# A change to a kernel

A Trainium2 kernel in raw Bass. Each change is traced through the code before it is run; then its result is given, and at the end why.

## The inputs

From the reference program:

~~~python
D_MODEL = 1024
BATCH = 1
SEQ = 256
DEPTH = 2
N_A = DEPTH // 2
N_B = DEPTH - N_A
D_FF = 2816
D_RNN = 1280
N_GATE_BLOCKS = 5
GATE_BW = D_RNN // N_GATE_BLOCKS
CONV_WIDTH = 4
LRU_C = 8.0
N_HEADS = 16
HEAD_DIM = D_MODEL // N_HEADS
DILATION_PAIRS = ((128, 1), (512, 4), (2048, 16))
N_GROUPS = len(DILATION_PAIRS)
DEEPNORM_ALPHA = float((2 * DEPTH) ** 0.25)
DEEPNORM_BETA = float((8 * DEPTH) ** -0.25)
LN_EPS = 1e-5
NEG_INF = -1e30
N_META = 16
CHUNK = 128
PAD = (-N_META) % CHUNK
RET_HEADS = 4
RET_DK = 48
RET_DV = 96
RET_QK = RET_HEADS * RET_DK
RET_W = RET_HEADS * RET_DV
POOL_WINDOWS = (2, 4, 8, 16)
POOL_GROUP = 64
POOL_W = len(POOL_WINDOWS) * POOL_GROUP
FOX_HEADS = 6
FOX_DH = 64
FOX_W = FOX_HEADS * FOX_DH
D_MIX = RET_W + POOL_W + FOX_W
IN_SPLITS = (RET_QK, RET_QK, RET_W, RET_W, POOL_W, FOX_W, FOX_W, FOX_W, FOX_HEADS)
D_IN = sum(IN_SPLITS)
D_FF_2 = -(-8 * D_MODEL // (3 * 256)) * 256
ROPE_BASE = 10000.0
NEG_INF_2 = -1e30
def setup_inputs(seed=0):
    out = dict(first_inputs(seed))
    for name, value in second_inputs(seed + 1).items():
        if name != "x":
            out[name + "_2"] = value
    return out
def setup_inputs(seed=0):
    import zlib
    import numpy as np
    out = dict(_drawn_inputs(seed))
    spreads = {}
    factors = {'rg_conv_b': 5.294,
     'rg_gate_b': 8.0,
     'ln_emb_g_2': 5.212,
     'ln_emb_b_2': 5.05,
     'ret_gn_g_2': 8.0,
     'ln1_g_2': 3.87,
     'ln1_b_2': 3.765,
     'ln2_g_2': 4.111,
     'ln2_b_2': 3.903}
    for name, (base, spread) in spreads.items():
        noise = np.random.default_rng([zlib.crc32(name.encode()), seed]).standard_normal(out[name].shape)
        drawn = base * np.exp(spread * noise) if base else spread * noise
        out[name] = __import__('jax').numpy.asarray(drawn.astype(out[name].dtype))
    for name, factor in factors.items():
        out[name] = (out[name] * factor).astype(out[name].dtype)
    return out
~~~

## The kernel

This version passes the check below. Parts that the changes do not touch are left out, as marked.

~~~python
import numpy as np
import concourse.bass as bass
from concourse import mybir
P = 128
D = 1024
KD = D // P
SEQ = 256
META = 16
TOK = SEQ + META
FF = 2816
KF = FF // P
HALF_F = KF // 2
# ... lines 13 to 31 left out
SLOTS = 4
AHEAD = 2
# ... lines 34 to 50 left out
N_PAR = C_BF + LAYERS_2
# ... lines 52 to 61 left out
class Stage:
    def __init__(self, name, chunks, tiles, units):
        self.name, self.chunks, self.tiles, self.units = name, chunks, tiles, units
        self.cols = tiles * P
        self.n0 = self.u0 = 0
def plan():
# ... lines 68 to 76 left out
    for st in s:
        st.n0, st.u0 = n, u
        n += st.chunks
        u += st.units
    for a, b in zip(s, s[1:]):
        a.next = b
    s[-1].next = None
    return s
def build(nc, x_in, meta_in, par_in, con_in, bias_in, con2_in, poolw_in, weights, out):
# ... lines 86 to 88 left out
    stages = plan()
    by_name = {st.name: st for st in stages}
# ... lines 91 to 114 left out
    con = place("con", [3 * P])
    ident, ones_d, ones_head = con[:, 0:P], con[:, P:2 * P], con[:, 2 * P:3 * P]
    par = place("par", [N_PAR])
    ab = place("ab", [N_LN * KD])
    eps = place("eps", [1])
# ... lines 120 to 124 left out
    spare = place("spare", [1])
# ... lines 126 to 167 left out
    w_a = place("w_a", [2, POOL_PAD + TOK])
    w_b = place("w_b", [2, POOL_PAD + TOK])
    std4 = place("std4", [TOK])
    cursor[0] = hhi_at + 10 * TOK * 4
    s_fox = place("s_fox", [2, FOX_SCORES])
    pT_fox = place("pT_fox", [2, KEYS_ALL])
    dg_fox = place("dg_fox", [2, 3, P])
    nmax_f = place("nmax_f", [2, 3])
    den_f = place("den_f", [2, 3])
    rden_f = place("rden_f", [2, 3])
    assert cursor[0] <= hlo_at
    cursor[0] = hlo_at + 10 * TOK * 4
    rot_in = place("rot_in", [4, TOK])
    rot = place("rot", [4, TOK])
    rtmp = place("rtmp", [2, TOK])
    sqh = place("sqh", [2, TOK])
    assert cursor[0] <= hlo_at + KF * TOK * 4
    psum = nc.psum_tensor("psum", [P, 8, 512], fp32)
    ps = psum.__enter__()
    sems = []
    def sem(name):
# ... lines 189 to 194 stand in the diff
    raw_landed = [sem(f"raw_landed{i}") for i in range(SLOTS)]
    w_hi_done = sem("w_hi_done")
    w_lo_done = sem("w_lo_done")
    chunk_used = sem("chunk_used")
    acc_free = sem("acc_free")
    x_hi_done = sem("x_hi_done")
    x_ready = sem("x_ready")
    ax_done = sem("ax_done")
    gate_done = sem("gate_done")
    h_hi_done = sem("h_hi_done")
    h_ready = sem("h_ready")
    mean_done = sem("mean_done")
    shift_done = sem("shift_done")
    shifted = sem("shifted")
    ax_shifted = sem("ax_shifted")
    xc_done = sem("xc_done")
    sums_done = sem("sums_done")
    stat_done = sem("stat_done")
    msq_done = sem("msq_done")
    sq_done = sem("sq_done")
    var_ready = sem("var_ready")
# ... lines 216 to 223 left out
    par_done = sem("par_done")
# ... lines 225 to 277 left out
    def steps(eng, count, body, start=0, done=0):
        full = (count - AHEAD) // SLOTS
        for s in range(SLOTS * done, SLOTS * start):
            body(s // SLOTS, s % SLOTS)
        if full - start > 1:
            with eng.Fori(start, full) as i:
                for j in range(SLOTS):
                    body(i, j)
        else:
            full = start
        for s in range(SLOTS * full, count):
            body(s // SLOTS, s % SLOTS)
    def at(st, i, j):
        return SLOTS * i + (st.n0 + j), (st.n0 + j) % SLOTS, i + (st.n0 + j) // SLOTS
    def ahead(st, i, j):
        cols = st.cols
        if isinstance(i, int) and SLOTS * i + j + AHEAD >= st.chunks:
            if st.next is None:
                return None
            cols = st.next.cols
        return *at(st, i, j + AHEAD), cols
    norms = [("out0", SEQ, "x"), ("rg_out", SEQ, "x"), ("out1", SEQ, "x"), ("out2", SEQ, "x"),
             ("o", SEQ, "x"), ("out3", SEQ, "y"), ("emb", TOK, "x"), ("mixo0", TOK, "x"),
             ("out4", TOK, "x"), ("mixo1", SEQ, "x"), ("out5", SEQ, "y")]
    norm_no = {name: n for n, (name, _, _) in enumerate(norms)}
    version, versions = {"start": 0}, 1
    for name, _, kind in norms:
        if kind == "x":
            version[name] = versions
            versions += 1
    tok0 = lambda T: TOK - T
    x_of = {}
    now = "start"
    for st in stages:
        x_of[st.name] = version[now]
        if st.name in norm_no:
            now = st.name if st.name in version else "emb"
    tokens = {st.name: SEQ if st.n0 < by_name["mix0"].n0 or st.n0 > by_name["mix1"].n0 else TOK for st in stages}
# ... lines 316 to 329 stand in the diff
                sp.wait_ge(w_lo_done, n - SLOTS + 1)
            sp.dma_start(raw[slot][:, 0:st.cols], weights[st.name][SLOTS * i + j]).then_inc(raw_landed[slot], 16)
        for st in stages:
            start = 0
# ... lines 334 to 339 stand in the diff
                sp.wait_ge(h_ready, KF + KR)
                sp.dma_start(dist[:, :], bias_in).then_inc(bias_landed, 16)
            if st.name == "out3":
                sp.wait_ge(at_ready, PAIRS)
                sp.dma_start(con2[:, :], con2_in).then_inc(con2_landed, 16)
                sp.dma_start(poolw[:, :, :, ], poolw_in).then_inc(con2_landed, 16)
            full = st.chunks // SLOTS
            if full - start > 1:
                with sp.Fori(start, full) as i:
                    for j in range(SLOTS):
                        load(st, i, j)
            else:
                full = start
            for s in range(SLOTS * full, st.chunks):
                load(st, s // SLOTS, s % SLOTS)
        for k in range(KD):
            sp.wait_ge(y_done, KD + k + 1)
            sp.dma_start(out[:, k, :], r[:, k, META:TOK]).then_inc(out_landed, 16)
        sp.wait_ge(out_landed, 16 * KD)
    @block.tensor
    def _(pe):
        def products(slot, tile, hi, lo, bank, T, start, stop):
            w = slice(tile * P, (tile + 1) * P)
# ... lines 363 to 375 left out
        def first_two(st):
            T = tokens[st.name]
            for j in range(2):
                pe.wait_ge(w_lo_done, st.n0 + j + 1)
            for k in range(KD):
                pe.wait_ge(x_ready, KD * x_of[st.name] + k + 1)
                for j in range(2):
                    last = products((st.n0 + j) % SLOTS, k, *x_tile(k, T), j, T, k == 0, k == KD - 1)
                    if k == KD - 1:
                        last.then_inc(chunk_used, 1)
        def all_from_x(st, behind):
            pe.wait_ge(acc_free, st.u0)
            first_two(st)
            for j in range(2, SLOTS):
                from_x(st, 0, j, j, behind(0, j))
            steps(pe, st.chunks, lambda i, j: from_x(st, i, j, j, behind(i, j)), start=1, done=1)
        def from_h(st, i, j, tiles, ready=None):
            T = tokens[st.name]
            t = slice(h_at(st), h_at(st) + T)
            n, slot, _ = at(st, i, j)
            pe.wait_ge(acc_free, SLOTS * i + (st.u0 + j - 3))
            pe.wait_ge(w_lo_done, n + 1)
            for k in range(tiles):
                if ready and j == 0 and isinstance(i, int) and i == 0:
                    ready(k)
                last = products(slot, k, h_hi[:, k, t], h_lo[:, k, t], j, T, k == 0, k == tiles - 1)
            last.then_inc(chunk_used, 1)
            shift(st, i, j)
# ... lines 404 to 409 stand in the diff
            st = by_name[f"in{f}"]
            all_from_x(st, lambda i, j: 2 * i + (st.u0 + j // 2 - 1))
            so = by_name[f"out{f}"]
            T = tokens[so.name]
            pe.wait_ge(acc_free, so.u0)
            def half(i, j):
                n, slot, _ = at(so, i, j)
                if j % 2 == 0:
                    pe.wait_ge(acc_free, 2 * i + (so.u0 + j // 2 - 1))
                pe.wait_ge(w_lo_done, n + 1)
                for t in range(HALF_F):
                    k = (j % 2) * HALF_F + t
                    if t == 0 or k >= KF - 2:
                        pe.wait_ge(h_ready, h_base[f] + (HALF_F if k == 0 else KF - 2 if t == 0 else k + 1))
                    last = products(slot, t, h_hi[:, k, 0:T], h_lo[:, k, 0:T], j // 2, T, k == 0, k == KF - 1)
                last.then_inc(chunk_used, 1)
                shift(so, i, j)
            steps(pe, so.chunks, half, start=1)
        def layer_norm(name):
            n = norm_no[name]
            T = norms[n][1]
            t = slice(tok0(T), TOK)
# ... lines 432 to 441 left out
            if name == "emb":
# ... lines 443 to 452 left out
            else:
# ... lines 454 to 457 left out
                pe.wait_ge(acc_free, by_name[name].u0 + by_name[name].units)
# ... lines 459 to 468 left out
        def recurrent():
            st = by_name["rg_u"]
            all_from_x(st, lambda i, j: SLOTS * i + (st.u0 + j - 3))
            sg = by_name["rg_gate"]
# ... lines 473 to 482 left out
            sy = by_name["rg_y"]
            pe.wait_ge(acc_free, sy.u0)
            steps(pe, sy.chunks, lambda i, j: from_x(sy, i, j, j, SLOTS * i + (sy.u0 + j - 3)))
            so = by_name["rg_out"]
            pe.wait_ge(acc_free, so.u0)
            steps(pe, so.chunks, lambda i, j: from_h(so, i, j, KR, ready=lambda k: pe.wait_ge(h_ready, KF + k + 1)))
        def keys_values():
            st = by_name["kv"]
# ... lines 491 to 497 left out
        def attention():
            st = by_name["q"]
# ... lines 500 to 506 left out
            def scores(a):
                hp, rows = a // 2, slice(HD * (a % 2), HD * (a % 2 + 1))
# ... lines 509 to 528 left out
            def values(a):
# ... lines 530 to 534 left out
                col = slice(HD * a, HD * (a + 1))
# ... lines 536 to 556 left out
            so = by_name["o"]
            steps(pe, so.chunks, lambda i, j: from_h(so, i, j, KD, ready=lambda k: pe.wait_ge(at_ready, k + 1)))
        def hybrid(l):
            st = by_name[f"mix{l}"]
# ... lines 561 to 568 left out
            def token_tiles(t):
                return slice(t * P, min((t + 1) * P, TOK))
            def fox_scores(h):
                rows = slice(HD * (h % 2), HD * (h % 2 + 1))
# ... lines 573 to 577 left out
                for q, (bank, c, n) in enumerate(((2, 0, P), (2, P, 2 * P), (3, 0, TOK))):
                    o = ps[0:P if q < 2 else META, bank, c:c + n]
                    nc.tensor.matmul(o, qf[rows, h // 2, token_tiles(q)], kf[rows, h // 2, 0:n], start=True, stop=False)
                    sel = con2[LOGIT_ROW:LOGIT_ROW + FOX_HEADS, B_SEL + h * P:B_SEL + h * P + (P if q < 2 else META)]
                    last = nc.tensor.matmul(o, sel, frow[LOGIT_ROW:LOGIT_ROW + FOX_HEADS, 1, 0:n], start=False, stop=True)
                last.then_inc(scored, 1)
            def fox_transposed(h):
# ... lines 585 to 587 left out
                for k in range(3):
                    for q in range(k, 3):
                        m = P if q < 2 else META
                        kn = P if k < 2 else META
# ... lines 592 to 595 left out
            def by_values(o, v, col, weights_t):
                for k in range(3):
                    kn = P if k < 2 else META
# ... lines 599 to 601 left out
            def fox_values(h):
# ... lines 603 to 607 left out
                by_values(o, vf_tok, slice(HD * h, HD * (h + 1)), pT_fox[:, h % 2, :]).then_inc(pv_done, 1)
            def transposes(src, tiles, dst_bank):
                for t in range(3):
                    for m in range(tiles):
                        last = nc.tensor.transpose(ps[0:P if t < 2 else META, dst_bank[t][0], dst_bank[t][1] + m * P:dst_bank[t][1] + (m + 1) * P],
# ... lines 613 to 634 left out
            def ret_scores(h):
                n = RET_HEADS * l + h
                rows = slice(32 * h, 32 * h + 32)
                if h >= 2:
                    pe.wait_ge(ret_d, n - 1)
                for k in range(3):
                    kn = P if k < 2 else META
                    o = ps[0:kn, 3 + h % 2, KEY_AT[k]:KEY_AT[k] + KEY_COLS[k]]
                    for half in range(2):
                        last = nc.tensor.matmul(o, rot[rows, 2 + half, token_tiles(k)], rot[rows, half, k * P:TOK],
                                                start=half == 0, stop=half == 1)
                last.then_inc(ret_s, 1)
            def ret_values(h):
# ... lines 648 to 651 left out
                by_values(acc(out_bank[h], 512), vr_tok, slice(P * h, P * (h + 1)), s_fox[:, h % 2, 0:KEYS_ALL]).then_inc(ret_o, 1)
# ... lines 653 to 659 left out
            pe.wait_ge(vt2_copied, 4 * l + 4)
            for m in range(2):
                last = nc.tensor.matmul(acc((2, 5)[m], TOK), poolw[:, l, m, :], w_b[:, m, POOL_PAD:], start=True, stop=True)
            last.then_inc(pool_mm, 1)
            for h in range(RET_HEADS):
                n = RET_HEADS * l + h
                pe.wait_ge(ret_osb, n + 1)
                nc.tensor.matmul(acc(out_bank[h], TOK), ones_head, osb[:, h, :], start=True, stop=True).then_inc(ret_mean, 1)
            for h in range(RET_HEADS):
                n = RET_HEADS * l + h
                pe.wait_ge(ret_sq, n + 1)
                last = nc.tensor.matmul(ps[0:RET_HEADS, 3, 0:TOK], con2[:, B_HEAD + RET_HEADS * h:B_HEAD + RET_HEADS * (h + 1)],
                                        sqh[:, h % 2, :], start=h == 0, stop=h == RET_HEADS - 1)
                last.then_inc(ret_var, 1)
            pe.wait_ge(ret_rstd, l + 1)
            for h in range(RET_HEADS):
                nc.tensor.matmul(acc(out_bank[h], TOK), con2[0:RET_HEADS, B_EXP + h * P:B_EXP + (h + 1) * P],
                                 std4[0:RET_HEADS, :], start=True, stop=True).then_inc(ret_bc, 1)
            so = by_name[f"mixo{l}"]
            def mixed(k):
                if k < RET_HEADS:
                    pe.wait_ge(ret_ready, RET_HEADS * l + k + 1)
# ... lines 682 to 688 stand in the diff
        layer_norm("rg_out")
        ffn(1)
        layer_norm("out1")
        keys_values()
        ffn(2)
        layer_norm("out2")
        attention()
        layer_norm("o")
        ffn(3)
        layer_norm("out3")
        layer_norm("emb")
        for l in range(LAYERS_2):
            hybrid(l)
            layer_norm(f"mixo{l}")
            ffn(4 + l)
            layer_norm(f"out{4 + l}")
    @block.scalar
    def _(act):
        own = [0]
        def link(ins):
            own[0] += 1
            ins.then_inc(act_step, 1)
            act.wait_ge(act_step, own[0])
        def round_chunk(n, slot, rnd, cols):
            act.wait_ge(raw_landed[slot], 16 * rnd + 16)
            if not isinstance(n, int) or n >= SLOTS:
# ... lines 715 to 734 stand in the diff
            def step(i, j):
                round_ahead(st, i, j)
                if j % 2 == 0:
                    p = 2 * i + j // 2
# ... lines 739 to 749 stand in the diff
            T = tokens[st.name]
            t = slice(tok0(T), TOK)
            if isinstance(i, int) and i + j == 0:
                return
            if isinstance(i, int) and i + j == 1:
                act.wait_ge(shifted, shifts_before(st) + 1)
                nc.scalar.activation(sq[:, 0, t], r[:, 0, t], ACT.Square).then_inc(sq_done, 1)
            act.wait_ge(acc_free, i + (st.u0 + j + 1))
            nc.scalar.activation(sq[:, i + j, t], r[:, i + j, t], ACT.Square).then_inc(sq_done, 1)
# ... lines 759 to 764 stand in the diff
            n = norm_no[name]
# ... lines 766 to 776 stand in the diff
                if kind == "x":
                    nc.scalar.activation(x_hi[:, k, t], r[:, k, t], ACT.Identity, bias=b(k)).then_inc(x_hi_done, 1)
                else:
                    nc.scalar.activation(r[:, k, t], r[:, k, t], ACT.Identity, bias=b(k)).then_inc(y_done, 1)
            if name == "out3":
                for k in range(KD):
                    act.wait_ge(shifted, n + 1 + k + 1)
                    nc.scalar.activation(sq[:, k, :], r[:, k, :], ACT.Square).then_inc(sq_done, 1)
            if kind == "x":
                for k in range(KD):
                    nc.scalar.activation(ax[:, k, t], r[:, k, t], ACT.Identity, scale=ALPHA,
                                         bias=ab[:, KD * n + k:KD * n + k + 1]).then_inc(ax_done, 1)
        def recurrent():
            st = by_name["rg_u"]
            col = lambda c, k: par[:, c + k:c + k + 1]
            for s in range(KR):
                round_ahead(st, s // SLOTS, s % SLOTS)
                act.wait_ge(chunk_used, st.n0 + s + 1)
                if s == 0:
                    act.wait_ge(pad_zero, 1)
                if s >= 2:
                    act.wait_ge(conv_done, s - 1)
# ... lines 799 to 802 left out
            sg = by_name["rg_gate"]
            act.wait_ge(spc_done, 1)
            for b in range(GATE_BLOCKS):
                round_ahead(sg, b // SLOTS, b % SLOTS)
                act.wait_ge(chunk_used, sg.n0 + b + 1)
# ... lines 808 to 819 left out
            sy = by_name["rg_y"]
            for s in range(KR):
# ... lines 822 to 824 left out
                act.wait_ge(chunk_used, sy.n0 + s + 1)
# ... lines 826 to 828 left out
            for half in range(2):
                c = slice(5 * half, 5 * half + 5)
                act.wait_ge(v_arg, 5 * half + 5)
                nc.scalar.activation(tnh[:, c, :], tnh[:, c, :], ACT.Sqrt).then_inc(v_root, 1)
            act.wait_ge(acc_free, sy.u0 + KR)
            for half in range(2):
                c = slice(5 * half, 5 * half + 5)
                nc.scalar.activation(ybr[:, c, :], ybr[:, c, :], ACT.Gelu_apprx_tanh).then_inc(gelu_done, 1)
            squares(by_name["rg_out"])
        def keys_values():
            st = by_name["kv"]
            for s in range(2 * KD):
                round_ahead(st, s // SLOTS, s % SLOTS)
                act.wait_ge(chunk_used, st.n0 + s + 1)
# ... lines 843 to 845 left out
            for t in range(2):
                for half in range(2):
                    nc.scalar.activation(v_tok[:, t, 512 * half:512 * half + 512], ps[:, 4 + 2 * t + half, :],
                                         ACT.Copy).then_inc(v_copied, 1)
        def attention():
            st = by_name["q"]
            def query(s):
                round_ahead(st, s // SLOTS, s % SLOTS)
                act.wait_ge(chunk_used, st.n0 + s + 1)
# ... lines 855 to 892 left out
            squares(by_name["o"])
        def hybrid(l):
            st = by_name[f"mix{l}"]
            f0 = FOX_HEADS * l
            lr = slice(LOGIT_ROW, LOGIT_ROW + FOX_HEADS)
            def tile(s):
                round_ahead(st, s // SLOTS, s % SLOTS)
                act.wait_ge(chunk_used, st.n0 + s + 1)
                src = acc(s % 2, TOK)
                if s == 0:
                    bf = par[lr, C_BF + l:C_BF + l + 1]
# ... lines 904 to 924 left out
            def exps(h):
                act.wait_ge(nmax_done, HEADS + f0 + h + 1)
                b = h % 2
                for q, (c, n) in enumerate(((0, P), (P, 2 * P), (3 * P, TOK))):
                    m = P if q < 2 else META
# ... lines 930 to 932 left out
            def copy_transposed(h):
# ... lines 934 to 938 left out
                nc.scalar.activation(pT_fox[0:META, h % 2, KEY_AT[2]:], ps[0:META, 4, KEY_AT[2]:KEYS_ALL], ACT.Copy).then_inc(pT_copied, 1)
# ... lines 940 to 942 left out
            def copy_values(n, dst, banks, cols):
                act.wait_ge(vt2_done, 2 * l + n + 1)
                for t in range(2):
                    ins = nc.scalar.activation(dst[:, t, 0:cols], ps[:, banks[t], 0:cols], ACT.Copy)
                    if t:
                        ins.then_inc(vt2_copied, 1)
                nc.scalar.activation(dst[0:META, 2, 0:cols], ps[0:META, banks[2], 0:cols], ACT.Copy).then_inc(vt2_copied, 1)
# ... lines 950 to 958 left out
                copy_transposed(h)
            tile(WIN_TILES - 1)
            round_output(2)
            copy_values(1, vr_tok, (6, 7, 2), RET_HEADS * P)
            act.wait_ge(acc_free, st.u0 + st.units)
            nc.scalar.activation(gsb[:, :, :], gsb[:, :, :], ACT.Silu).then_inc(silu2, 1)
            out_bank = (0, 1, 6, 7)
            for h in range(RET_HEADS):
                act.wait_ge(ret_o, RET_HEADS * l + h + 1)
                nc.scalar.activation(osb[:, h, :], acc(out_bank[h], TOK), ACT.Copy).then_inc(ret_osb, 1)
            act.wait_ge(pool_mm, l + 1)
            for m in range(2):
                nc.scalar.activation(h_hi[:, RET_HEADS + m, :], acc((2, 5)[m], TOK), ACT.Copy,
                                     scale=par[:, C_PS + 2 * l + m:C_PS + 2 * l + m + 1]).then_inc(pool_hi, 1)
            for h in range(RET_HEADS):
                n = RET_HEADS * l + h
                act.wait_ge(ret_xc, n + 1)
                if h >= 2:
                    act.wait_ge(ret_var, n - 1)
                nc.scalar.activation(sqh[:, h % 2, :], osb[:, h, :], ACT.Square).then_inc(ret_sq, 1)
            act.wait_ge(ret_var, RET_HEADS * (l + 1))
            nc.scalar.activation(std4[0:RET_HEADS, :], ps[0:RET_HEADS, 3, 0:TOK], ACT.Sqrt,
# ... lines 981 to 987 stand in the diff
        layer_norm("rg_out")
        ffn(1)
        layer_norm("out1")
        keys_values()
        ffn(2)
        layer_norm("out2")
        attention()
        layer_norm("o")
        ffn(3)
        layer_norm("out3")
        layer_norm("emb")
        for l in range(LAYERS_2):
            hybrid(l)
            layer_norm(f"mixo{l}")
            ffn(4 + l)
            layer_norm(f"out{4 + l}")
    @block.vector
    def _(dve):
        own = [0]
        def link(ins):
            own[0] += 1
            ins.then_inc(dve_step, 1)
            dve.wait_ge(dve_step, own[0])
        V = nc.vector
        f = lambda ap: ap.bitcast(fp32)
        def rest_of_chunk(n, slot, rnd, cols):
            dve.wait_ge(w_hi_done, n + 1)
# ... lines 1015 to 1020 stand in the diff
        def log1p(e, s, s2, p):
            link(V.tensor_scalar(s, e, 2.0, None, ALU.add))
            link(V.reciprocal(s, s))
            link(V.tensor_tensor(s, s, e, ALU.mult))
            link(V.tensor_tensor(s2, s, s, ALU.mult))
            link(V.tensor_scalar(p, s2, 1.0 / 17, None, ALU.mult))
            for odd in (15, 13, 11, 9, 7, 5, 3):
                link(V.scalar_tensor_tensor(p, p, 1.0 / odd, s2, ALU.add, ALU.mult))
# ... lines 1029 to 1040 stand in the diff
            link(V.scalar_tensor_tensor(s, p, 1.0, s, ALU.add, ALU.mult))
            link(V.tensor_scalar(s2, par[:, C_LAM:C_LAM + KR], -1.0, 0.0, ALU.mult, ALU.max))
            link(V.scalar_tensor_tensor(s, s, 2.0, s2, ALU.mult, ALU.add))
            link(V.tensor_scalar(nspc[:, :], s, -8.0, None, ALU.mult))
            V.tensor_scalar(spc[:, :], s, 8.0, None, ALU.mult).then_inc(spc_done, 1)
            dve.sem_inc(par_done, 1)
        def ffn(fn):
            st = by_name[f"in{fn}"]
            T = tokens[st.name]
            h0 = h_base[fn]
            def step(i, j):
                rest_ahead(st, i, j)
                if j % 2:
                    b = j // 2
                    p = 2 * i + b
                    dve.wait_ge(chunk_used, SLOTS * i + (st.n0 + j + 1))
                    dve.wait_ge(gate_done, 2 * i + (KF * fn + b + 1))
                    V.tensor_tensor(prod[:, b, 0:T], sgate[:, b, 0:T], acc(j, T), ALU.mult).then_inc(acc_free, 1)
                    dve.wait_ge(acc_free, 2 * i + (st.u0 + b + 1))
                    V.tensor_copy(h_hi[:, p, 0:T], prod[:, b, 0:T]).then_inc(h_hi_done, 1)
# ... lines 1061 to 1067 stand in the diff
                rest_ahead(so, i, j)
                if j % 2:
                    add_tile(so, 2 * i, j // 2, j // 2, SLOTS * i + (so.n0 + j + 1), 0.5 if fn < 4 else 1.0)
            steps(dve, so.chunks, out_step, start=1)
        def new_sums(st):
            dve.wait_ge(ax_done, KD * (x_of[st.name] + 1))
            link(V.memset(sums[:, :, :], 0.0))
        def add_tile(st, i, j, bank, chunks_used, scale):
            T = tokens[st.name]
            t = slice(tok0(T), TOK)
            m = i + j
            first = isinstance(i, int) and m == 0
            last = isinstance(i, int) and m == KD - 1
            def less_shift(tile, signal):
                return V.scalar_tensor_tensor(tile, acc(7, T), float(-KD), tile, ALU.mult, ALU.add).then_inc(signal, 1)
            def add_square(late):
                dve.wait_ge(sq_done, i + (KD * norm_no[st.name] + j - late + 1))
                return V.tensor_tensor(sums[:, 1, t], sums[:, 1, t], sq[:, i + (j - late), t], ALU.add)
            if isinstance(i, int) and m == 1:
                dve.wait_ge(shift_done, norm_no[st.name] + 1)
                less_shift(r[:, 0, t], shifted)
                dve.wait_ge(shifted, shifts_before(st) + 1)
                V.tensor_tensor(sums[:, 0, t], sums[:, 0, t], r[:, 0, t], ALU.add)
            if not first:
                less_shift(ax[:, m, t], ax_shifted)
                dve.wait_ge(ax_shifted, i + ((KD - 1) * n_sums[st.name] + j))
            if last:
                link(add_square(2))
# ... lines 1096 to 1101 stand in the diff
                dve.wait_ge(acc_free, i + (st.u0 + j + 1))
                V.tensor_tensor(sums[:, 0, t], sums[:, 0, t], r[:, m, t], ALU.add)
        def add_to_ax(st):
            new_sums(st)
            def step(i, j):
                rest_ahead(st, i, j)
                add_tile(st, SLOTS * i, j, j, SLOTS * i + (st.n0 + j + 1), 1.0)
            steps(dve, st.chunks, step)
        def layer_norm(name):
            n = norm_no[name]
            _, T, kind = norms[n]
            t = slice(tok0(T), TOK)
            nt = len(token_starts(T))
            def centre(k):
                if name == "emb":
                    dve.wait_ge(sq_done, KD * n + k + 2)
                mean = acc(4, T).unsqueeze(1).broadcast_to([P, 2, T])
                V.tensor_tensor(r[:, k:k + 2, t], r[:, k:k + 2, t], mean, ALU.subtract).then_inc(xc_done, 1)
            if name == "emb":
                dve.wait_ge(shift_done, n + 1)
                for k in range(KD):
                    dve.wait_ge(y_done, k + 1)
# ... lines 1124 to 1135 left out
            for k in range(KD + 1):
# ... lines 1137 to 1140 left out
                if k < KD:
                    V.scalar_tensor_tensor(r[:, k, t], r[:, k, t], par[:, C_G + KD * n + k:C_G + KD * n + k + 1],
                                           acc(6, T), ALU.mult, ALU.mult).then_inc(xn_done, 1)
                if k and kind == "x":
                    c = C_B + KD * n + k - 1
                    dve.wait_ge(x_hi_done, KD * v + k)
                    V.scalar_tensor_tensor(x_lo[:, k - 1, t], r[:, k - 1, t], par[:, c:c + 1], f(x_hi[:, k - 1, t]),
                                           ALU.add, ALU.subtract).then_inc(x_ready, 1)
        def recurrent():
            st = by_name["rg_u"]
            V.memset(upad[:, :, 0:CONV - 1], 0.0).then_inc(pad_zero, 1)
            for s in range(KR):
                rest_ahead(st, s // SLOTS, s % SLOTS)
                dve.wait_ge(u_raw, s + 1)
                dve.wait_ge(acc_free, st.u0 + s + 1)
                for j in range(CONV - 1):
                    ins = V.scalar_tensor_tensor(uc[:, s, :], upad[:, s % 2, j:j + SEQ],
                                                 par[:, C_CW + j * KR + s:C_CW + j * KR + s + 1], uc[:, s, :], ALU.mult, ALU.add)
# ... lines 1159 to 1166 left out
            sg = by_name["rg_gate"]
            for b in range(GATE_BLOCKS):
                rest_ahead(sg, b // SLOTS, b % SLOTS)
                dve.wait_ge(acc_free, sg.u0 + b + 1)
                c = slice(2 * b, 2 * b + 2)
                V.tensor_tensor(uc[:, c, :], uc[:, c, :], ybr[:, c, :], ALU.mult).then_inc(iu_done, 1)
            sy = by_name["rg_y"]
            for s in range(KR):
                rest_ahead(sy, s // SLOTS, s % SLOTS)
                dve.wait_ge(dec_done, s + 1)
                link(V.tensor_tensor(a2[:, s % 2, :], dec[:, s, :], dec[:, s, :], ALU.mult))
                V.scalar_tensor_tensor(tnh[:, s, :], a2[:, s % 2, :], 1.0, tnh[:, s, :], ALU.add, ALU.mult).then_inc(v_arg, 1)
            for half in range(2):
                c = slice(5 * half, 5 * half + 5)
                dve.wait_ge(v_root, half + 1)
                link(V.tensor_tensor(uc[:, c, :], uc[:, c, :], tnh[:, c, :], ALU.mult))
                for s in range(5 * half, 5 * half + 5):
                    V.tensor_tensor_scan(tnh[:, s, :], dec[:, s, :], uc[:, s, :], 0.0, ALU.mult, ALU.add).then_inc(dve_step, 1)
                    own[0] += 1
                dve.wait_ge(dve_step, own[0])
                dve.wait_ge(gelu_done, half + 1)
                link(V.tensor_tensor(dec[:, c, :], tnh[:, c, :], ybr[:, c, :], ALU.mult))
                for s in range(5 * half, 5 * half + 5):
                    V.tensor_copy(h_hi[:, s, 0:SEQ], dec[:, s, :]).then_inc(h_hi_done, 1)
                for s in range(5 * half, 5 * half + 5):
                    dve.wait_ge(h_hi_done, KF + s + 1)
                    V.tensor_tensor(h_lo[:, s, 0:SEQ], dec[:, s, :], f(h_hi[:, s, 0:SEQ]), ALU.subtract).then_inc(h_ready, 1)
            add_to_ax(by_name["rg_out"])
        def keys_values():
            st = by_name["kv"]
            steps(dve, st.chunks, lambda i, j: rest_ahead(st, i, j))
        def attention():
            st = by_name["q"]
            def rest(s):
                rest_ahead(st, s // SLOTS, s % SLOTS)
            def bias_max(a):
                slope = float(2.0 ** (-8.0 * (a + 1) / HEADS))
                b = a % 2
                dve.wait_ge(scored, a + 1)
                if a >= 2:
                    dve.wait_ge(pT_done, a - 1)
                for bank, c, n in ((2, 0, GROUPS * P), (3, GROUPS * P, 2 * SEQ), (4, GROUPS * P + 2 * SEQ, SEQ)):
                    ins = V.scalar_tensor_tensor(s_at[:, b, c:c + n], dist[:, c:c + n], slope, ps[:, bank, 0:n],
                                                 ALU.mult, ALU.add)
                ins.then_inc(biased, 1)
                dve.wait_ge(biased, a + 1)
                V.tensor_reduce(nmax[:, b, 0:1], s_at[:, b, 0:GROUPS * P], AX.X, ALU.max, negate=True)
                V.tensor_reduce(nmax[:, b, 1:2], s_at[:, b, GROUPS * P:], AX.X, ALU.max, negate=True).then_inc(nmax_done, 1)
            def diagonals(a):
                b = a % 2
                dve.wait_ge(probs, a + 1)
                link(V.reciprocal(rden[:, b, :], den[:, b, :]))
                for q in range(2):
                    ins = V.tensor_scalar(dg[:, b, q, :], ident, rden[:, b, q:q + 1], None, ALU.mult)
                ins.then_inc(dg_done, 1)
# ... lines 1222 to 1243 left out
            add_to_ax(by_name["o"])
        def hybrid(l):
            st = by_name[f"mix{l}"]
            f0 = FOX_HEADS * l
            lr = slice(LOGIT_ROW, LOGIT_ROW + FOX_HEADS)
            k2 = lambda c, n: con2[:, c:c + n]
            def rest(s):
                rest_ahead(st, s // SLOTS, s % SLOTS)
# ... lines 1252 to 1259 left out
            def mask_max(h):
# ... lines 1261 to 1266 left out
                V.tensor_tensor(s_fox[0:META, b, 3 * P:], ps[0:META, 3, 0:TOK],
                                con2[0:META, B_MASK + 3 * P:B_MASK + FOX_SCORES], ALU.add).then_inc(biased, 1)
# ... lines 1269 to 1271 left out
                V.tensor_reduce(nmax_f[0:META, b, 2:3], s_fox[0:META, b, 3 * P:], AX.X, ALU.max, negate=True).then_inc(nmax_done, 1)
            def diagonals(h):
# ... lines 1274 to 1276 left out
                link(V.reciprocal(rden_f[0:META, b, 2:3], den_f[0:META, b, 2:3]))
                for q in range(3):
                    m = P if q < 2 else META
                    ins = V.tensor_scalar(dg_fox[0:m, b, q, 0:m], con[0:m, 0:m], rden_f[0:m, b, q:q + 1], None, ALU.mult)
# ... lines 1281 to 1285 left out
            def rotate(which):
# ... lines 1287 to 1289 left out
                for half, (p, q, op) in enumerate(((cos, sin, ALU.subtract), (sin, cos, ALU.add))):
                    V.tensor_tensor(rtmp[:, 0, :], x1, p, ALU.mult)
                    link(V.tensor_tensor(rtmp[:, 1, :], x2, q, ALU.mult))
                    ins = V.tensor_tensor(rot[:, 2 * which + half, :], rtmp[:, 0, :], rtmp[:, 1, :], op)
                    ins.then_inc(rot_done, 1)
                    dve.wait_ge(rot_done, 4 * l + 2 * which + half + 1)
            def pool():
# ... lines 1297 to 1299 left out
                both = slice(0, 2)
# ... lines 1301 to 1304 left out
                tok = slice(POOL_PAD, end)
                half = P // 2
                for m in range(2):
                    V.tensor_copy(w_b[0:half, m, tok], w_a[0:half, m, tok]).then_inc(dve_step, 1)
# ... lines 1309 to 1329 left out
            def decay(h):
# ... lines 1331 to 1336 left out
                V.tensor_tensor(s_fox[0:META, h % 2, KEY_AT[2]:KEYS_ALL], ps[0:META, 3 + h % 2, KEY_AT[2]:KEYS_ALL],
                                con2[0:META, c + KEY_AT[2]:c + KEYS_ALL], ALU.mult).then_inc(ret_d, 1)
# ... lines 1339 to 1345 left out
            for m in range(2):
                dve.wait_ge(pool_hi, 2 * l + m + 1)
                V.scalar_tensor_tensor(h_lo[:, RET_HEADS + m, :], acc((2, 5)[m], TOK),
                                       par[:, C_PS + 2 * l + m:C_PS + 2 * l + m + 1], f(h_hi[:, RET_HEADS + m, :]),
# ... lines 1350 to 1353 left out
            for h in range(RET_HEADS):
# ... lines 1355 to 1357 left out
                link(V.scalar_tensor_tensor(osb[:, h, :], osb[:, h, :], par[:, c:c + 1], acc(out_bank[h], TOK), ALU.mult, ALU.mult))
# ... lines 1359 to 1362 left out
            add_to_ax(by_name[f"mixo{l}"])
# ... lines 1364 to 1376 left out
        layer_norm("out3")
        layer_norm("emb")
# ... lines 1379 to 1388 left out
def constants():
    con = np.zeros((P, 3, P), np.float32)
    con[:, 0] = np.eye(P)
    con[:, 1] = 1.0 / D
    con[:RET_DV, 2] = 1.0 / RET_DV
# ... lines 1394 to 1425 left out
    c2[:META, B_MASK + 5 * P:B_MASK + 5 * P + META] = below[:META, :META]
    for n, w in enumerate(POOL_WINDOWS):
        rows = slice(64 * (n % 2), 64 * (n % 2) + 64)
        c2[rows, B_CNT + (n // 2) * TOK:B_CNT + (n // 2 + 1) * TOK] = 1.0 / np.minimum(np.arange(TOK) + 1, w)
    return con.reshape(P, 3 * P), bias, c2
def chunks(w, halves=1):
# ... lines 1432 to 1459 left out
def kernel(**inputs):
# ... lines 1461 to 1468 left out
    for f in range(6):
        weights[f"in{f}"] = chunks(ffn_in[f])
        weights[f"out{f}"] = chunks(ffn_out[f], 2)
    y_cols, u_cols = np.split(a["rg_w_in"][0], 2, axis=1)
    weights["rg_u"], weights["rg_y"] = chunks(u_cols), chunks(y_cols)
    gate = a["rg_gate_w"][0].reshape(2, GATE_BLOCKS, 2, P, 2, P)
    weights["rg_gate"] = np.ascontiguousarray(gate.transpose(1, 3, 0, 4, 2, 5).reshape(GATE_BLOCKS, P, 8 * P))
    weights["rg_out"] = chunks(a["rg_w_out"][0])
    weights["kv"] = chunks(a["kv_w"])
    q = a["attn_w_q"][0].reshape(D, GROUPS, PAIRS, P).transpose(0, 2, 1, 3)
    weights["q"] = chunks(q.reshape(D, GROUPS * PAIRS * P))
    weights["o"] = chunks(a["attn_w_o"][0])
    for l in range(LAYERS_2):
        weights[f"mix{l}"] = chunks(hybrid_columns(a["w_in_2"][l]))
        weights[f"mixo{l}"] = chunks(hybrid_rows(a["w_out_2"][l]))
# ... lines 1484 to 1488 left out
    par = np.zeros((P, N_PAR), f32)
    par[:, C_G:C_B] = tiles(np.concatenate(gains))
    par[:, C_B:C_CW] = tiles(np.concatenate(shifts))
    par[:, C_CW:C_CB] = tiles(a["rg_conv_w"][0].reshape(-1))
    par[:, C_CB:C_GB] = tiles(a["rg_conv_b"][0])
    par[:, C_GB:C_LAM] = tiles(a["rg_gate_b"][0].reshape(-1))
    par[:, C_LAM:C_GN] = tiles(a["rg_lam"][0])
    par[:RET_DV, C_GN:C_PS] = a["ret_gn_g_2"].reshape(-1, RET_DV).T
    par[:, C_PS:C_BF] = tiles(a["pool_scale_2"].reshape(-1))
    par[LOGIT_ROW:LOGIT_ROW + FOX_HEADS, C_BF:] = a["b_f_2"].T
    poolw = np.zeros((P, LAYERS_2, 2, P), f32)
    for l in range(LAYERS_2):
        for n in range(len(POOL_WINDOWS)):
            s = slice(64 * (n % 2), 64 * (n % 2) + 64)
            poolw[s, l, n // 2, s] = a["pool_w_2"][l, n]
    con, bias, con2 = constants()
    feature_major = lambda v: np.ascontiguousarray(v.reshape(-1, KD, P).transpose(2, 1, 0))
    arrays = {"x": feature_major(a["x"][0]), "meta": feature_major(a["meta_2"]), "par": par, "con": con,
# ... lines 1507 to 1511 left out
    build(nc, d["x"], d["meta"], d["par"], d["con"], d["bias"], d["con2"], d["poolw"],
# ... lines 1513 to 1515 left out
~~~

## The check

Each version is built for the chip and then run in the instruction-level simulator with its race detector on. The run must end, and the outputs must be finite and agree with the reference within bounds. A version can fail by a data race, a semaphore race, a deadlock, NaN or inf, wrong values, a read of memory that it has not written, or a refusal by the build. The simulator fills memory that was never written with NaN and refuses most reads of bytes that still belong to an earlier tile.

## Change 1, to the kernel above

~~~diff
--- before.py
+++ after.py
@@ -189,6 +189,7 @@
         s = nc.semaphore(name)
         sems.append(s)
         return s.__enter__()
+    x_landed = sem("x_landed")
     inputs_in = sem("inputs_in")
     bias_landed = sem("bias_landed")
     con2_landed = sem("con2_landed")
@@ -316,14 +317,12 @@
     h_at = lambda st: META if st.name == "mixo1" else 0
     token_starts = lambda T: [tok0(T) + min(t * P, T - P) for t in range(-(-T // P))]
     n_sums = {name: n for n, name in enumerate(x[0] for x in norms if x[0] != "emb")}
+    behind_norm = {a.next.name for a in stages if a.name in norm_no and a.next}
     shifts_before = lambda st: norm_no[st.name] + (KD - 1 if norm_no[st.name] > norm_no["emb"] else 0)
     acc = lambda bank, T: ps[:, bank, 0:T]
     h_base = [0, KF + KR, 2 * KF + KR, 3 * KF + KR, 4 * KF + KR, 5 * KF + KR]
     @block.sync
     def _(sp):
-        sp.dma_start(r[:, :, META:TOK], x_in).then_inc(inputs_in, 16)
-        sp.dma_start(par[:, :], par_in).then_inc(inputs_in, 16)
-        sp.dma_start(con[:, :], con_in).then_inc(inputs_in, 16)
         def load(st, i, j, first=False):
             n, slot, _ = at(st, i, j)
             if not first:
@@ -334,6 +333,11 @@
             if st.n0 == 0:
                 for j in range(SLOTS):
                     load(st, 0, j, first=True)
+                    if j < 2:
+                        half = slice(KD // 2 * j, KD // 2 * (j + 1))
+                        sp.dma_start(r[:, half, META:TOK], x_in[:, half, :]).then_inc(x_landed, 16)
+                sp.dma_start(par[:, :], par_in).then_inc(inputs_in, 16)
+                sp.dma_start(con[:, :], con_in).then_inc(inputs_in, 16)
                 sp.dma_start(r[:, :, 0:META], meta_in).then_inc(inputs_in, 16)
                 start = 1
             if st.name == "in1":
@@ -404,6 +408,7 @@
         def shift(st, i, j):
             if isinstance(i, int) and i == 0 and j == (2 if st.chunks == 2 * KD else 1):
                 T = tokens[st.name]
+                pe.wait_ge(inputs_in, 48)
                 pe.wait_ge(acc_free, st.u0 + 1)
                 nc.tensor.matmul(acc(7, T), ones_d, r[:, 0, tok0(T):TOK], start=True, stop=True).then_inc(shift_done, 1)
         def ffn(f):
@@ -682,7 +687,6 @@
                 elif k == RET_HEADS:
                     pe.wait_ge(pool_ready, 2 * l + 2)
             steps(pe, so.chunks, lambda i, j: from_h(so, i, j, MIX_K, ready=mixed))
-        pe.wait_ge(inputs_in, 64)
         ffn(0)
         layer_norm("out0")
         recurrent()
@@ -715,20 +719,30 @@
                 act.wait_ge(chunk_used, n - SLOTS + 1)
             nc.scalar.activation(whi[slot][:, 0:cols], raw[slot][:, 0:cols], ACT.Copy).then_inc(w_hi_done, 1)
         def round_ahead(st, i, j):
+            if st.name in behind_norm and isinstance(i, int) and i == 0 and j < 2:
+                return
             a = ahead(st, i, j)
             if a:
                 round_chunk(*a)
+        def before_norm(st):
+            nc.scalar.activation(spare[:, :], eps[:, :], ACT.Sqrt)
+            if st.next:
+                round_chunk(*ahead(st.next, 0, 0))
         def start():
-            act.wait_ge(inputs_in, 64)
-            for n in range(AHEAD):
-                round_chunk(n, n, 0, stages[0].cols)
+            round_chunk(0, 0, 0, stages[0].cols)
             for k in range(KD):
+                act.wait_ge(x_landed, 16 * (k // (KD // 2) + 1))
                 nc.scalar.activation(x_hi[:, k, META:TOK], r[:, k, META:TOK], ACT.Copy).then_inc(x_hi_done, 1)
+                if k == 1:
+                    round_chunk(1, 1, 0, stages[0].cols)
+        def parameters():
             for k in range(KD):
                 nc.scalar.activation(ax[:, k, META:TOK], r[:, k, META:TOK], ACT.Copy, scale=ALPHA).then_inc(ax_done, 1)
+            act.wait_ge(inputs_in, 48)
             nc.scalar.activation(ab[:, :], par[:, C_B:C_B + N_LN * KD], ACT.Copy, scale=ALPHA).then_inc(par_done, 1)
             link(nc.scalar.activation(lser[:, 0, :], par[:, C_LAM:C_LAM + KR], ACT.Abs))
             nc.scalar.activation(lser[:, 1, :], lser[:, 0, :], ACT.Exp, scale=-1.0).then_inc(ser_e, 1)
+            act.wait_ge(par_done, 2)
         def ffn(f):
             st = by_name[f"in{f}"]
             T = tokens[st.name]
@@ -739,11 +753,15 @@
                     act.wait_ge(chunk_used, SLOTS * i + (st.n0 + j + 1))
                     act.wait_ge(acc_free, 2 * i + (st.u0 + j // 2 - 1))
                     nc.scalar.activation(sgate[:, j // 2, 0:T], acc(j, T), ACT.Silu).then_inc(gate_done, 1)
-            steps(act, st.chunks, step, start=int(st.n0 == 0))
+            steps(act, st.chunks, step, start=1)
+            if f == 0:
+                parameters()
             so = by_name[f"out{f}"]
             def out_step(i, j):
                 round_ahead(so, i, j)
                 if j % 2:
+                    if isinstance(i, int) and SLOTS * i + j == so.chunks - 1:
+                        before_norm(so)
                     square(so, 2 * i, j // 2)
             steps(act, so.chunks, out_step, start=1)
         def square(st, i, j):
@@ -759,6 +777,8 @@
         def squares(st):
             def step(i, j):
                 round_ahead(st, i, j)
+                if SLOTS * i + j == st.chunks - 1:
+                    before_norm(st)
                 square(st, SLOTS * i, j)
             steps(act, st.chunks, step)
         def layer_norm(name):
@@ -766,11 +786,13 @@
             _, T, kind = norms[n]
             t = slice(tok0(T), TOK)
             nt = len(token_starts(T))
-            nc.scalar.activation(spare[:, :], eps[:, :], ACT.Sqrt)
             act.wait_ge(stat_done, n + 1)
             nc.scalar.activation(msq[:, 0:nt], ps[:, 5, 0:nt], ACT.Square).then_inc(msq_done, 1)
             act.wait_ge(var_ready, n + 1)
             nc.scalar.activation(std_t[:, 0:nt], var_t[:, 0:nt], ACT.Sqrt, bias=eps[:, 0:1]).then_inc(std_done, 1)
+            nxt = None if name == "out3" else by_name["out3" if name == "emb" else name].next
+            if nxt:
+                round_chunk(*ahead(nxt, 0, 1))
             b = lambda k: par[:, C_B + KD * n + k:C_B + KD * n + k + 1]
             for k in range(KD):
                 act.wait_ge(xn_done, KD * n + k + 1)
@@ -981,7 +1003,6 @@
                                  bias=eps[0:RET_HEADS, 0:1]).then_inc(ret_std, 1)
             squares(by_name[f"mixo{l}"])
         start()
-        act.wait_ge(par_done, 2)
         ffn(0)
         layer_norm("out0")
         recurrent()
@@ -1015,6 +1036,8 @@
             V.tensor_tensor(wlo[slot][:, 0:cols], raw[slot][:, 0:cols], f(whi[slot][:, 0:cols]),
                             ALU.subtract).then_inc(w_lo_done, 1)
         def rest_ahead(st, i, j):
+            if st.name in behind_norm and isinstance(i, int) and i + j == 0:
+                return
             a = ahead(st, i, j)
             if a:
                 rest_of_chunk(*a)
@@ -1029,12 +1052,14 @@
         def start():
             link(V.memset(eps[:, :], LN_EPS))
             dve.sem_inc(acc_free, SLOTS)
-            for n in range(AHEAD):
-                rest_of_chunk(n, n, 0, stages[0].cols)
+            rest_of_chunk(0, 0, 0, stages[0].cols)
             for k in range(KD):
                 dve.wait_ge(x_hi_done, k + 1)
                 V.tensor_tensor(x_lo[:, k, META:TOK], r[:, k, META:TOK], f(x_hi[:, k, META:TOK]),
                                 ALU.subtract).then_inc(x_ready, 1)
+                if k == 1:
+                    rest_of_chunk(1, 1, 0, stages[0].cols)
+        def parameters():
             dve.wait_ge(ser_e, 1)
             s, s2, p = lser[:, 2, :], lser[:, 3, :], lser[:, 4, :]
             log1p(lser[:, 1, :], s, s2, p)
@@ -1061,7 +1086,9 @@
                     dve.wait_ge(h_hi_done, 2 * i + (h0 + b + 1))
                     V.tensor_tensor(h_lo[:, p, 0:T], prod[:, b, 0:T], f(h_hi[:, p, 0:T]),
                                     ALU.subtract).then_inc(h_ready, 1)
-            steps(dve, st.chunks, step)
+            steps(dve, st.chunks, step, start=1)
+            if fn == 0:
+                parameters()
             so = by_name[f"out{fn}"]
             new_sums(so)
             def out_step(i, j):
@@ -1096,6 +1123,8 @@
                 add_square(1).then_inc(sums_done, 1)
             elif not first and not (isinstance(i, int) and m == 1):
                 add_square(2)
+            if last and st.next:
+                rest_of_chunk(*ahead(st.next, 0, 0))
             dve.wait_ge(chunk_used, chunks_used)
             V.scalar_tensor_tensor(r[:, m, t], acc(bank, T), scale, ax[:, m, t], ALU.mult, ALU.add).then_inc(acc_free, 1)
             if not first and not last:
~~~

### Trace

1. The hunks in order.
 - A new semaphore `x_landed`.
 - New set `behind_norm`. The three opening DMAs move out of the top of the SP program.
 - SP issues the first four weight chunks, the two halves of `r` on `x_landed` after chunks 0 and 1, then `par`, `con` and meta on `inputs_in` (3 x 16 = 48).
 - PE waits for `inputs_in` 48 inside `shift`, and its opening wait for 64 goes.
 - ACT `round_ahead` skips trips 0 and 1 of stages in `behind_norm`. `before_norm` and a line in `layer_norm` round those chunks early. `start` is split into `start` and `parameters`. `ffn` steps use `start=1`.
 - DVE `rest_ahead` skips trip 0 of those stages, `add_tile` does that chunk early, `start` is split, and `ffn` steps use `start=1`.

2. `inputs_in` on PE. The first reader of `con` on PE in the printed `ffn(0)` is `shift`, which uses `ones_d`. It waits for 48, the full total of three DMAs. The meta columns 0:16 are covered by that total too. This closes.

3. `par` on ACT and DVE. ACT waits for 48 before building `ab`, then increments `ser_e`. DVE reads `par` only after `ser_e` 1. ACT's wait for `par_done` 2 needs DVE's `sem_inc`. DVE reaches it after its in0 trips, all of whose `gate_done` values ACT has already produced. `ax_done` reaches 8 before DVE `new_sums(out0)`. There is no cycle here. The placement of `lser`, now used while `h_hi` and `h_lo` are live, is in left-out lines and is not judged.

4. `x_landed`. For k = 0..3 ACT waits for 16, and for k = 4..7 for 32. Both half DMAs may be in flight on one semaphore. The Trainium skill's DMA page warns that early engine completions of the second transfer can fill the count of the first, so 16 does not prove that half 0 has landed. Can ACT read `r[:, 0..3]` too early? On the chip, yes. Whether the simulator splits the increments or keeps the queue in order is not shown, so this remains a possible fault.

5. ACT chunk order around out0 (16 chunks, next stage rg_u, first chunk N). `steps` with start 1 gives trips 0..3 unrolled, `Fori(1, 3)`, then trips 12..15 unrolled. Trip 14 rounds N, trip 15 rounds N+1, `before_norm` rounds `ahead(next, 0, 0)` = N+2, and `layer_norm` rounds N+3. In rg_u, trips 0 and 1 are then skipped and trip 2 rounds N+4. Each chunk is rounded once.

6. Is there a wait cycle at that end? Rounding N+2 waits for `chunk_used` >= N-1, which is chunk 14 of out0. PE chunk 14 needs the accumulator freed by DVE tile 5, already done. DVE's final tile waits for `w_hi_done` N+3, which ACT gives before squaring tile 7. Rounding N+3 waits for chunk 15, which PE finishes without DVE tile 7. No cycle.

7. ACT in other stages. `squares` runs over 8 chunks: full = (8-2)//4 = 1, not above 1, so all trips are Python integers and the test for the last chunk works. Recurrent, keys_values and attention call `round_ahead(st, s // SLOTS, s % SLOTS)` with integers, so the skip applies. For out3, `nxt` is None, and emb selects mix0, so N+3 is rounded once. out5 has no next stage, and both new calls are guarded.

8. DVE in the same place. `add_tile` with `last` does N+2. The next stage must skip trip 0, then do N+3 at trip 1. The skip demands `isinstance(i, int) and i + j == 0`. The `ffn` steps became `start=1`, so trip 0 is an integer there. Recurrent and attention pass integers, and hybrid's `rest(s)` has the same form.

9. Does keys_values on DVE have an integer trip 0? Its line is untouched: `steps(dve, st.chunks, lambda i, j: rest_ahead(st, i, j))`. The default is start = 0. ACT's `for s in range(2 * KD)` over the same stage gives kv 16 chunks. Then full = (16-2)//4 = 3, full - start = 3 > 1, and `with eng.Fori(0, 3) as i` makes `i` a loop value. The skip test is false in every one of those trips.

10. kv follows out1: the engine programs run `layer_norm("out1")`, then `keys_values()`, and out1 is in `norm_no`. So kv is in `behind_norm`, and DVE `add_tile(out1)` at m = 7 has done kv chunk M+2 (M = kv.n0). The loop by hand:
 - Trip i=0, j=0: `at(st, 0, 2)` = M+2, done a second time.
 - Trip i=0, j=1: M+3.
 - Middle trip i=1, j=0: M+6.
 - Last loop trip i=2, j=3: M+13.
 - Unrolled trips 12..15: M+14, M+15, then the next stage's first two.
 So exactly one chunk is repeated, and `w_lo_done` is one too high from there on.

11. What guards the repeat? `rest_of_chunk` waits for `w_hi_done` M+3, long met, then reads `raw[slot]` and `whi[slot]` and writes `wlo[slot]`, slot = (M+2)%4.
 - SP's load of M+6 into the same raw slot waits for `w_lo_done` >= M+6-4+1 = M+3. The first pass supplied that count before the norm, so the DMA is free to write `raw[slot]` while or before DVE reads it again. Nothing on DVE waits for that `raw_landed`.
 - PE may use chunk M+2 once `w_lo_done` is M+3, also already supplied. The repeated write of `wlo[slot]` is unordered with PE's reads.

12. The surplus count spreads further. After the repeat, PE's wait for M+4 is met before the low part of M+3 is written. SP's loads are also released one chunk early, and later stages inherit the offset. Extra increments only loosen `>=` waits, so this makes no hang.

13. Ranking. The repeated kv chunk is reached on every schedule, and leaves raw reads unordered with a DMA and `wlo` writes unordered with PE. Wrong values would also follow, but the race detector should meet the unordered accesses first. The shared `x_landed` comes earlier in the run and could be reported as a semaphore race, yet that depends on how increments are modelled. The forecast is a data race in the kv stage.

Verdict before the run: it fails with a data race (chance of passing: 5 in 100).

### Result

The version failed with a semaphore race.

~~~text
SemaphoreRace: Activation (I-10872) waits for semaphore $100 x_landed >= 16, which can be met by SP (I-128) (incremented it to 16) and also by SP (I-130) (incremented it to 32): on hardware the wait may pass after either.
~~~

## Trying a fix

Step 4 found this race: Activation's wait for `x_landed` >= 16 admits both SP half loads, I-128 (16) and I-130 (32), so each half needs its own semaphore. Steps 9 to 11 found a second fault, the repeated kv chunk, which an integer first trip cures.

~~~diff
--- before.py
+++ after.py
@@ -190,5 +190,5 @@
         sems.append(s)
         return s.__enter__()
-    x_landed = sem("x_landed")
+    x_landed = [sem(f"x_landed{i}") for i in range(2)]
     inputs_in = sem("inputs_in")
     bias_landed = sem("bias_landed")
@@ -336,5 +336,5 @@
                     if j < 2:
                         half = slice(KD // 2 * j, KD // 2 * (j + 1))
-                        sp.dma_start(r[:, half, META:TOK], x_in[:, half, :]).then_inc(x_landed, 16)
+                        sp.dma_start(r[:, half, META:TOK], x_in[:, half, :]).then_inc(x_landed[j], 16)
                 sp.dma_start(par[:, :], par_in).then_inc(inputs_in, 16)
                 sp.dma_start(con[:, :], con_in).then_inc(inputs_in, 16)
@@ -732,5 +732,5 @@
             round_chunk(0, 0, 0, stages[0].cols)
             for k in range(KD):
-                act.wait_ge(x_landed, 16 * (k // (KD // 2) + 1))
+                act.wait_ge(x_landed[k // (KD // 2)], 16)
                 nc.scalar.activation(x_hi[:, k, META:TOK], r[:, k, META:TOK], ACT.Copy).then_inc(x_hi_done, 1)
                 if k == 1:
@@ -1224,5 +1224,5 @@
         def keys_values():
             st = by_name["kv"]
-            steps(dve, st.chunks, lambda i, j: rest_ahead(st, i, j))
+            steps(dve, st.chunks, lambda i, j: rest_ahead(st, i, j), start=1)
         def attention():
             st = by_name["q"]
~~~

Each half of `r` now has its own count of 16, raised by one DMA. In kv, `start=1` makes trips 0 to 3 integers, so trip 0 is skipped and the loop covers 1 and 2; no chunk repeats. One more semaphore is used. The remaining risk is the unprinted placement of `lser`, whose use now comes after the `in0` trips and may overlap live data. A pass is likelier than not. Chance of passing: 77 in 100.

The patched version passed the check.

The run confirms the patched version in the simulator; it was not run on a chip. The patch cures the `x_landed` race: each half of `r` keeps its own DMA and its own full count of 16, and ACT still starts on half 0 without waiting for half 1. One semaphore with every wait at 32 would also be free of this race, but ACT would then wait for both halves. The patch gives up no part of the change. The `kv` line, which removes the repeated chunk by the code, was never tested alone. The passing run met no fault from the placement of `lser`, whose lines are left out.

## Why change 1 failed

The message gives the fault: either of two increments can meet the wait. An increment that a wait does not count, but that could also help to meet it, must be ordered after the wait, or after the increments that the wait counts; here the second half's increment is ordered after neither. The Trainium skill's DMA page gives the reason: completion is not FIFO per issuing engine, and two in-flight DMAs on one semaphore can fill each other's count, as observed on trn2. A chip could therefore copy stale `r[:, 0..3]` into `x_hi`. Before the change, the wait on `inputs_in` was for 64, the total of its four DMAs.

The trace in hindsight. Step 4 found the wait and cited the right rule, then left it as "a possible fault", because it took the verdict to depend on how the simulator models increments. Two DMAs on one semaphore, with nothing ordering their completions and a threshold below their total, were enough.

Step 13 then ranked it below the `kv` fault. That was wrong, although step 13 itself says that `x_landed` comes earlier in the run: ACT reaches this wait in `start()`, before `ffn(0)`, while `kv` comes after `layer_norm("out1")`.

The repeated chunk of steps 9 to 12 does follow from the printed code. The failing run reported only the `x_landed` race, so no run shows what the check would report for `kv`.

To carry over. When a change puts two DMAs on one semaphore, compare each wait's threshold with the total of all increments that can be in flight: a wait for less than that total does not identify which transfer landed, unless the increments that it leaves out are ordered after the wait or after those that it counts. Where neither order holds, treat that as a definite fault and rank it by where its wait stands in the program.
